# A change to a kernel

A Trainium2 kernel in Tile for eight cores. Each change is traced through the code before it is run; then its result is given, and at the end why.

## The inputs

From the reference program:

~~~python
D_MODEL = 1024
BATCH = 1
SEQ = 1024
DEPTH = 1
N_META = 16
BLOCK = 128
FRONT = BLOCK
BR_WIDTH = D_MODEL // 2
N_BRANCH = 4
HG_HEADS = 4
HG_DK = BR_WIDTH // HG_HEADS
SB_HEADS = 8
SB_DH = BR_WIDTH // SB_HEADS
POOL_WINDOWS = (2, 4, 8, 16)
POOL_GROUP = BR_WIDTH // len(POOL_WINDOWS)
CONV_WIDTH = 3
D_FF = 4 * D_MODEL
N_SPLIT = 11
IN_COLS = N_SPLIT * BR_WIDTH + N_BRANCH * D_MODEL
EPS = 1e-6
kernel_name = "hybrid_hgrn2_pool_stickbreak_shortconv"
F32 = jnp.float32
_drawn_inputs = setup_float32
def setup_float32(seed: int = 0) -> dict:
    key = jax.random.key(0)
    ks = jax.random.split(key, 16)
    def nrm(k, shape, fan_in):
        return jax.random.normal(k, shape, F32) * (fan_in ** -0.5)
    def gain(k, shape, s=0.02):
        return 1.0 + s * jax.random.normal(k, shape, F32)
    return {
        "x": jax.random.normal(ks[0], (BATCH, SEQ, D_MODEL), F32),
        "meta_tokens": jax.random.normal(ks[1], (N_META, D_MODEL), F32),
        "lb_logits": 0.5 * jax.random.normal(ks[2], (DEPTH, BR_WIDTH), F32),
        "norm1_g": gain(ks[3], (DEPTH, D_MODEL)),
        "w_in": nrm(ks[4], (DEPTH, D_MODEL, IN_COLS), D_MODEL),
        "hg_norm_g": gain(ks[5], (DEPTH, BR_WIDTH)),
        "pool_w": nrm(ks[6], (DEPTH, len(POOL_WINDOWS), POOL_GROUP, POOL_GROUP), POOL_GROUP),
        "pool_scale": gain(ks[7], (DEPTH, BR_WIDTH), 0.1),
        "conv_w": nrm(ks[8], (DEPTH, CONV_WIDTH, BR_WIDTH), CONV_WIDTH),
        "w_branch": nrm(ks[9], (DEPTH, N_BRANCH, BR_WIDTH, D_MODEL), BR_WIDTH),
        "w_o": nrm(ks[10], (DEPTH, D_MODEL, D_MODEL), D_MODEL),
        "norm2_g": gain(ks[11], (DEPTH, D_MODEL)),
        "w_up": nrm(ks[12], (DEPTH, D_MODEL, D_FF), D_MODEL),
        "w_down": nrm(ks[13], (DEPTH, D_FF, D_MODEL), D_FF),
        "final_norm_g": gain(ks[14], (D_MODEL,)),
    }
def setup_float32(seed=0):
    import zlib
    import numpy as np
    out = dict(_drawn_inputs(seed))
    spreads = {}
    factors = {'meta_tokens': 2.864,
     'norm1_g': 2.753,
     'hg_norm_g': 64.0,
     'norm2_g': 11.296,
     'final_norm_g': 8.246,
     'pool_scale': 4.47}
    for name, (base, spread) in spreads.items():
        noise = np.random.default_rng([zlib.crc32(name.encode()), seed]).standard_normal(out[name].shape)
        drawn = base * np.exp(spread * noise) if base else spread * noise
        out[name] = __import__('jax').numpy.asarray(drawn.astype(out[name].dtype))
    for name, factor in factors.items():
        out[name] = (out[name] * factor).astype(out[name].dtype)
    return out
def setup_inputs():
    return {k: jnp.asarray(v).astype(jnp.bfloat16) for k, v in setup_float32(0).items()}
~~~

## The kernel

This version passes the check below. Parts that the changes do not touch are left out, as marked.

~~~python
import numpy as np
import ml_dtypes
import concourse.bass as bass
from concourse import mybir
from concourse.replica_groups import PhysicalAddress, get_dma_mask_from_physical, logical_to_physical_core_id
ACT = mybir.ActivationFunctionType
ALU = mybir.AluOpType
BF = mybir.dt.bfloat16
F32 = mybir.dt.float32
GROUPS = [list(range(8))]
EPS = 1e-6
LEVELS = (32, 16, 8, 4, 2, 1)
WINDOWS = (2, 4, 8, 16)
LATER = 150
DEPTH = 4
C_ID = 0
C_PAR = C_ID + 128
C_M = C_PAR + 128
C_BAND = C_M + 448
C_HB = C_BAND + 128
C_SUF = C_HB + 512
C_CHI = C_SUF + 128
C_SUFB = C_CHI + 2
C_ONE = C_SUFB + 128
C_FUT = C_ONE + 128
C_MASK = C_FUT + 128
C_SEL = C_MASK + 896
C_N = C_SEL + 64
def _tables():
    t = np.zeros((8, 128, C_N), np.float32)
    i = np.arange(128)
    for pid in range(8):
        p, h = pid // 2, pid % 2
        w = WINDOWS[p]
        for tl in range(64):
# ... lines 36 to 45 left out
            for c in range(8):
                q, o = c // 2, 64 * (c % 2) + tl
                for a in range(tl - w + 1, tl + 1):
                    if a < 0:
                        t[pid, 16 * c + 16 + a, C_HB + 128 * q + o] = 1.0 / w
                    elif q == 0:
                        t[pid, 64 * (c % 2) + a, C_BAND + o] += 1.0 / w
                if q == 0:
# ... lines 54 to 68 left out
        for l, s in enumerate(LEVELS):
            m = (i[:, None] // (2 * s) == i[None, :] // (2 * s)) & (i[:, None] % (2 * s) < s) & (i[None, :] % (2 * s) >= s)
            t[pid, :, C_MASK + l * 128:C_MASK + (l + 1) * 128] = m
        t[pid, :, C_MASK + 768:C_MASK + 896] = np.eye(128)
    return t.astype(ml_dtypes.bfloat16)
def input_shard_spec():
    return {}
def kernel(tc, ins, outs):
    nc = tc.nc
    out = outs[0]
    pid = nc.partition_id()
    pair = pid // 2
    half = pid % 2
    tabs = nc.inline_tensor(_tables(), "mixer_tables")
    w_in = ins["w_in"][0].rearrange("(k p) f -> p k f", p=128)
    x = ins["x"][0]
    def a2a(stream, *pairs):
        with tc.collective(replica_groups=GROUPS, shared_outs=[d[:] for d, _ in pairs], sems=1, stream=stream) as cc:
            (recv,) = cc.sems
            inc = 0
            for d, s in pairs:
                inc += cc.remote_dma_broadcast_einops(d[:], s[:], remote_sem=recv, rearrange="R p S f -> S p R f")
            cc.wait_inc(recv, inc, acquire=[d[:] for d, _ in pairs])
    def after(later, earlier, sync=False):
        cls = mybir.DependencyClass.Sync if sync else mybir.DependencyClass.NoSync
        tc.add_manual_dep(later.ins, earlier.ins.name, mybir.DependencyInfo(cls, mybir.DependencyReason.DATA), reason="order")
    from contextlib import ExitStack
    with ExitStack() as es:
        cp = es.enter_context(tc.sbuf_pool(name="const", bufs=1))
        wp = es.enter_context(tc.sbuf_pool(name="wts", bufs=2))
        pp = es.enter_context(tc.psum_pool(name="mm", bufs=3))
        pt = es.enter_context(tc.psum_pool(name="tp", bufs=2))
        pgp = es.enter_context(tc.psum_pool(name="gt", bufs=1))
        pa = es.enter_context(tc.psum_pool(name="acc", bufs=2))
        ct = cp.tile([128, C_N], BF, name="ct")
        vrow = cp.tile([8, 128], BF, name="vrow")
        vrow2 = cp.tile([13, 128], BF, name="vrow2")
        fg = cp.tile([128, 1024], BF, name="fg")
        vcol = cp.tile([128, 21], F32, name="vcol")
        neghalf = cp.tile([128, 1], F32, name="neghalf")
        g_recv = cp.tile([128, 8, 512], BF, name="g_recv")
        b_recv = [cp.tile([128, 8, 64], BF, name=f"b_recv{i}") for i in range(3)]
        xr = cp.tile([128, 1024], BF, name="xr")
        s_recv = cp.tile([128, 8, 128], BF, name="s_recv")
        wbr = ins["w_branch"][0]
        wo_r = ins["w_o"][0].rearrange("(k p) d -> p k d", p=128)
        wu_r = ins["w_up"][0].rearrange("(k p) f -> p k f", p=128)
        wd_r = ins["w_down"][0].rearrange("(k p) d -> p k d", p=128)
        flight = []
        gate_by = []
        def piece(dst, src, limit):
            ld = nc.sync.dma_start(out=dst, in_=src)
            while gate_by:
                after(ld, gate_by.pop(), sync=True)
            if limit:
                if len(flight) >= DEPTH:
                    after(ld, flight[-DEPTH], sync=True)
                flight.append(ld)
        def slot(pool, rows, tag="wslot", bufs=None, limit=True):
            t = pool.tile([128, 8, 1024], BF, name="wslot", tag=tag, bufs=bufs)
            for k in range(8):
                piece(t[:, k:k + 1, :], rows(k), limit)
            return t
        def up_slot(pool, q, tag="wslot", bufs=None):
            t = pool.tile([128, 8, 1024], BF, name="wslot", tag=tag, bufs=bufs)
            for v in range(4):
                for w in range(2):
                    piece(t[:, 4 * w:4 * w + 4, 256 * v:256 * v + 256], wu_r[:, 4 * w:4 * w + 4, 1024 * q + 256 * v:1024 * q + 256 * v + 256], True)
            return t
        ident = ct[:, C_ID:C_ID + 128]
        with ExitStack() as e1:
            ep = e1.enter_context(tc.sbuf_pool(name="early", bufs=1))
            sp = e1.enter_context(tc.sbuf_pool(name="p1", bufs=1))
            rp = e1.enter_context(tc.sbuf_pool(name="ring", bufs=2))
            e2t = wp.tile([128, 2048], F32, name="e2t", tag="e2", bufs=1)
            fl = e2t[:, 0:1152].rearrange("p (j c) -> p j c", j=9)
            early = [wp.tile([128, 8192], BF, name=f"early{v}", tag=f"u{v}", bufs=1) for v in range(2)]
            hO = early[0][:, 0:4096].rearrange("p (k t) -> p k t", k=8)
            w_tc = early[0][:, 4096:6656].rearrange("p (k c) -> p k c", k=8)
# ... lines 148 to 154 left out
            hA = sp.tile([128, 9 * 1024 + 64], BF, name="hA")
            hS = hA[:, 0:9216].rearrange("p (r k t) -> p r k t", r=9, k=8)
            w_gt = sp.tile([128, 8, 512], BF, name="w_gt")
            w_pool = sp.tile([128, 128], BF, name="w_pool")
            xall = wp.tile([128, 8, 1024], BF, name="xall", tag="xs", bufs=1)
            ctr = tabs[bass.ds(pid, 1), :, :].rearrange("o p c -> (o p) c")
            def wload(dst, seg, width, idx):
                nc.sync.dma_start(out=dst, in_=w_in[:, :, bass.ds(idx * width + 512 * seg, width)])
            def xload(r):
                nc.sync.dma_start(out=xall[:, r, :], in_=x[128 * r:128 * r + 128, :])
            xload(0)
            xload(1)
            nc.sync.dma_start(out=ct[:, 0:128], in_=ctr[:, 0:128])
            nc.sync.dma_start(out=vrow[0:8, :], in_=ins["norm1_g"][0].rearrange("(k p) -> k p", p=128))
            wload(w_tc[:, :, 0:64], 7, 64, pid)
            xload(2)
            wload(w_tc[:, :, 64:192], 2, 128, pair)
            xload(3)
            nc.sync.dma_start(out=ct[:, 128:256], in_=ctr[:, 128:256])
            wload(w_tc[:, :, 192:320], 1, 128, pair)
            xload(4)
            nc.sync.dma_start(out=xm[:], in_=ins["meta_tokens"][:, :])
            xload(5)
            xload(6)
            wload(w_qk[:, :, 0:64], 5, 64, pid)
            wload(w_qk[:, :, 64:128], 6, 64, pid)
            xload(7)
            nc.sync.dma_start(out=ct[:, 256:C_N], in_=ctr[:, 256:C_N])
            nc.sync.dma_start(out=vrow2[0:8, :], in_=ins["norm2_g"][0].rearrange("(k p) -> k p", p=128))
            nc.sync.dma_start(out=vrow2[8:9, :], in_=ins["hg_norm_g"][0:1, bass.ds(pair * 128, 128)])
            nc.sync.dma_start(out=vrow2[9:10, :], in_=ins["pool_scale"][0:1, bass.ds(pair * 128, 128)])
            nc.sync.dma_start(out=vrow2[10:13, :], in_=ins["conv_w"][0][:, bass.ds(pair * 128, 128)])
            for n, seg in ((0, 0), (4, 10), (2, 8), (3, 9)):
                wload(w_own[:, n], seg, 128, pair)
            wload(w_p[:, :, :], 4, 128, pair)
            wload(w_own[:, 1], 3, 128, pair)
            nc.sync.dma_start(out=w_pool[:], in_=ins["pool_w"][0][bass.ds(pair, 1)].rearrange("o c d -> (o c) d"))
            nc.sync.dma_start(out=w_gt[:], in_=w_in[:, :, bass.ds(pid * 512 + 5632, 512)])
            def branch_slot(m):
                return slot(wp, lambda k: wbr[2 * m + k // 4, 128 * (k % 4):128 * (k % 4) + 128].rearrange("(k p) d -> p k d", p=128), limit=False)
            w_b1 = branch_slot(1)
            w_b0 = branch_slot(0)
            nc.sync.dma_start(out=fg[:], in_=ins["final_norm_g"][:].unsqueeze(0).to_broadcast([128, 1024]))
            w_u = []
            vv_w = rp.tile([128, 512], BF, name="vv_w", tag="am")
            b_send = [sp.tile([128, 8, 64], BF, name=f"b_send{i}") for i in range(3)]
            nc.gpsimd.memset(neghalf[:], -0.5)
            warm = pgp.tile([128, 512], F32, name="warm", tag="gt")
            nc.vector.memset(vv_w[:], 0.0)
            tails = {}
            def chain(inst, eng):
                if eng in tails:
                    after(inst, tails[eng])
                tails[eng] = inst
                return inst
            def keep_warm(n):
                for _ in range(n):
                    chain(nc.tensor.matmul(warm[:], vv_w[:, 0:128], vv_w[:], start=True, stop=True), "pe")
            keep_warm(9)
            vip = sp.tile([128, 8, 128], BF, name="vip")
            vv = sp.tile([128, 8, 128], BF, name="vv")
            vv_m = sp.tile([128, 2, 64], BF, name="vv_m")
            vip_m = sp.tile([16, 128], BF, name="vip_m")
            qT = sp.tile([128, 1024], BF, name="qT")
            kT = sp.tile([128, 1040], BF, name="kT")
            future = sp.tile([128, 1040], BF, name="future")
            keeps = [sp.tile([128, 1042], F32, name=f"keep{v}") for v in range(2)]
            gbc = vcol[:, 0:8].unsqueeze(2).to_broadcast([128, 8, 128])
            class Norm:
                def __init__(self, src, rows, dst):
                    self.src, self.rows, self.dst = src, rows, dst
                def square(self):
                    self.ss = rp.tile([128, 1], F32, name="ss", tag="ss", bufs=3)
                    chain(nc.scalar.activation(xr[0:self.rows, :], self.src, ACT.Square, accum_out=self.ss[0:self.rows]), "act")
                def mean(self):
                    r = self.rows
                    m = self.ms = rp.tile([128, 1], F32, name="ms", tag="ms", bufs=3)
                    chain(nc.vector.tensor_scalar(m[0:r], self.ss[0:r], 1.0 / 1024, EPS, ALU.mult, ALU.add), "dve")
                def power(self):
                    r = self.rows
                    self.rs = rp.tile([128, 1], F32, name="rs", tag="rs", bufs=3)
                    chain(nc.gpsimd.tensor_tensor(self.rs[0:r], self.ms[0:r], neghalf[0:r, 0:1], ALU.pow), "pool")
                def scale(self):
                    r = self.rows
                    self.hb = ep.tile([128, 1152], BF, name="hb", tag="hb", bufs=2)[:, 0:1024]
                    chain(nc.vector.tensor_scalar(self.hb[0:r], self.src, self.rs[0:r], None, ALU.mult), "dve")
                def turn(self):
                    r = self.rows
                    self.tp = pt.tile([128, 8, 128], BF, name="tpA", tag="tp")
                    for k in range(8):
                        chain(nc.tensor.transpose(self.tp[:, k, 0:r], self.hb[0:r, 128 * k:128 * k + 128], ident[0:r, 0:r]), "pe")
                def evac(self):
                    r = self.rows
                    chain(nc.vector.tensor_tensor(self.dst, self.tp[:, :, 0:r], gbc[:, :, 0:r], ALU.mult), "dve")
            kt = sp.tile([128, 9, 128], BF, name="kt")
            sig_k = []
            par = ct[:, C_PAR:C_PAR + 128].rearrange("p (a b) -> p a b", a=2)
            bps = {}
            def block(b, c0=0, c1=320):
                rows = 16 if b < 0 else 128
                if b not in bps:
                    bps[b] = pp.tile([128, 512], F32, name="psB", tag="mm")
                ps = bps[b]
                for k in range(8):
                    lhs = hS[:, 0, k, 112:128] if b < 0 else hS[:, b + 1, k, :]
                    chain(nc.tensor.matmul(ps[0:rows, c0:c1], lhs, w_tc[:, k, c0:c1], start=(k == 0), stop=(k == 7)), "pe")
            def spread(b):
                rows = 16 if b < 0 else 128
                ps = bps[b]
                if b < 0:
                    vtmp, vsrc0 = vv_m[0:16], vmt[0:16, 8, :]
                    chain(nc.scalar.copy(vip_m[:], ps[0:16, 64:192]), "act")
                    chain(nc.scalar.activation(kt[0:16, 8, :], ps[0:16, 192:320], ACT.Sigmoid, scale=-1.0), "act")
                    chain(nc.scalar.copy(fl[0:16, 8, :], ps[0:16, 192:320]), "act")
                else:
                    vtmp, vsrc0 = vv[:, b, :].rearrange("p (a b) -> p a b", a=2), vmt[:, b, :]
                    sig_k.append(chain(nc.scalar.activation(kt[:, b, :], ps[:, 192:320], ACT.Sigmoid, scale=-1.0), "act"))
                    chain(nc.scalar.copy(fl[:, b, :], ps[:, 192:320]), "act")
                    chain(nc.scalar.copy(vip[:, b, :], ps[:, 64:192]), "act")
                chain(nc.scalar.copy(vsrc0, ps[0:rows, 0:64]), "act")
                chain(nc.gpsimd.tensor_tensor(vtmp, vsrc0.unsqueeze(1).to_broadcast([rows, 2, 64]), par[0:rows], ALU.mult), "pool")
            def qk(b0, n, between=None):
                ps = pp.tile([128, 512], F32, name="psQ", tag="mm")
                for k in range(8):
                    if between and k == 4:
                        between()
                    rhs = hS[:, 0, k, 112:128] if b0 < 0 else hS[:, b0 + 1:b0 + 5, k, :]
                    chain(nc.tensor.matmul(ps[:, 0:n], w_qk[:, k, :], rhs, start=(k == 0), stop=(k == 7)), "pe")
                c0 = 0 if b0 < 0 else 16 + 128 * b0
                if b0 >= 0:
                    nc.scalar.copy(qT[0:64, c0 - 16:c0 - 16 + n], ps[0:64, 0:n])
                nc.vector.tensor_copy(kT[0:64, c0:c0 + n], ps[64:128, 0:n])
            def win(off):
                return hA[:, bass.ds(off, 1024)].rearrange("p (k t) -> p k t", k=8)
            sb_out = sp.tile([128, 8, 128], BF, name="sb_out")
            sbp = {}
            def stick(i):
                pe = lambda inst: chain(inst, "pe")
                W = 16 + 128 * (i + 1)
                o0 = 1040 - W
                keep = keeps[i % 2]
                am = rp.tile([128, 1040], BF, name="am", tag="am")
                at = rp.tile([128, 9, 128], BF, name="at", tag="at")
                sgs = []
                for lo_, hi_ in ((0, 400), (400, 912), (912, 1040)):
# ... lines 300 to 302 left out
                    zp = pp.tile([128, 512], F32, name="zp", tag="mm")
                    pe(nc.tensor.matmul(zp[:, 0:hi_ - lo_], qT[:, 128 * i:128 * i + 128], kT[:, lo_:hi_], start=True, stop=True))
                    sgs.append(nc.scalar.activation(keep[:, o0 + lo_:o0 + hi_], zp[:, 0:hi_ - lo_], ACT.Sigmoid, scale=-0.125))
                    if i == 7 and lo_ == 400:
                        yield sgs
                        sgs = []
                yield sgs
                dve = nc.vector.tensor_tensor_scan(keep[:, o0:1040][:, ::-1], keep[:, o0:1040][:, ::-1], future[:, o0:1040][:, ::-1], 1.0, ALU.mult, ALU.max)
                sub = (nc.vector if i > 5 else nc.gpsimd).tensor_tensor(am[:, 0:W], keep[:, o0 + 1:1041], keep[:, o0:1040], ALU.subtract)
                if i > 3:
                    chain(dve, "dve")
                    if i > 5:
                        chain(sub, "dve")
                yield
                tp = pt.tile([128, 8, 128], BF, name="tpS", tag="tp")
                for j in range(i + 1):
                    pe(nc.tensor.transpose(tp[:, j, :], am[:, 16 + 128 * j:144 + 128 * j], ident))
                if i < 7:
                    pe(nc.tensor.transpose(tp[:, i + 1, :], am[:, 0:128], ident))
                    (nc.vector.tensor_copy if i == 3 else nc.scalar.copy)(at[:, 0:i + 2, :], tp[:, 0:i + 2, :])
                else:
                    tpm = pt.tile([128, 8, 128], BF, name="tpM", tag="tp")
                    pe(nc.tensor.transpose(tpm[:, 0, :], am[:, 0:128], ident))
                    nc.scalar.copy(at[:, 0:8, :], tp[:])
                    nc.vector.tensor_copy(at[:, 8, :], tpm[:, 0, :])
                yield
                if i in (0, 7):
                    sbp[0] = pa.tile([128, 512], F32, name="oS", tag="acc")
                op = sbp[0]
                o = op[:, 128 * (i % 4):128 * (i % 4) + 128]
                for j in range(i + 1):
                    pe(nc.tensor.matmul(o, vv[:, j, :], at[:, j, :], start=(j == 0), stop=False))
                pe(nc.tensor.matmul(o, vv_m[:].rearrange("p a b -> p (a b)"), at[:, i + 1, :], start=False, stop=True))
                if i in (3, 4):
                    sbp[1] = (nc.vector.tensor_copy if i == 3 else nc.scalar.copy)(sb_out[:, i // 4 * 4:i // 4 * 4 + 4, :], op[:].rearrange("p (a b) -> p a b", a=4))
                yield
            st = [stick(i) for i in range(8)]
            def own_copy(r):
                nc.vector.tensor_copy(hO[:, :, 64 * r:64 * r + 64], win(half * 64 + 1024 * (r + 1))[:, :, 0:64])
                nc.vector.tensor_copy(hH[:, :, r, :], win(half * 960 + (1024 * (r + 1) + 48 - 960))[:, :, 0:16])
            N = [Norm(xall[:, b, :], 128, hS[:, b + 1]) for b in range(8)]
            N.insert(5, Norm(xm[:], 16, hS[:, 0, :, 112:128]))
            def zeros():
                chain(nc.gpsimd.memset(hS[:, 0, :, 0:112], 0.0), "pool")
                chain(nc.vector.memset(future[:, 0:912], 0.0), "dve")
                chain(nc.gpsimd.memset(fl[:, 8, :], 0.0), "pool")
                chain(nc.gpsimd.memset(vv_m[:], 0.0), "pool")
                chain(nc.vector.memset(qT[64:128, :], 0.0), "dve")
                chain(nc.vector.memset(kT[64:128, :], 0.0), "dve")
                chain(nc.gpsimd.memset(hA[:, 9216:9280], 0.0), "pool")
                for v in range(2):
                    chain(nc.gpsimd.memset(keeps[v][:, 1040:1042], 1.0), "pool")
            warm_sig = cp.tile([128, 1], F32, name="warm_sig")
            chain(nc.scalar.activation(warm_sig[:], neghalf[:], ACT.Sigmoid), "act")
            steps = """
                Z S0 M0 P0 S1 C0 M1 P1 T0 V C1 E0 T1 W S2 M2 P2 B0a C2 E1 T2 S3 M3 P3 B1a E2 B0b B1b C3 T3 S4 M4 P4 C4
                S5 X0 B2 E3 M5 P5 C5 T4 S6 M6 P6 B3 S7 X1 E4 C6 T5 S8 X2 E5 M7 P7 C7 Q X3 E6 M8 P8 C8 B4 T7 B5 T8 X4 Bm E7 E8 X5 Xm
            """
            for step in steps.split():
                op, a = step[0], step[1:]
                if op == "S":
                    N[int(a)].square()
                elif op == "M":
                    N[int(a)].mean()
                elif op == "P":
                    N[int(a)].power()
                elif op == "C":
                    N[int(a)].scale()
                elif op == "T":
                    N[int(a)].turn()
                elif op == "E":
                    N[int(a)].evac()
                elif op == "W":
                    keep_warm(2)
                elif op == "Q":
                    qk(0, 512, N[6].turn)
                elif op == "Z":
                    zeros()
                elif op == "V":
                    vps = pa.tile([128, 8, 128], BF, name="vps", tag="acc")
                    chain(nc.tensor.transpose(vps[:, 0, 0:8], vrow[:], ident[0:8, 0:8]), "pe")
                    chain(nc.vector.tensor_copy(vcol[:, 0:8], vps[:, 0, 0:8]), "dve")
                elif op == "B":
                    b = -1 if a == "m" else int(a[0])
                    block(b, *{"a": (0, 192), "b": (192, 320)}.get(a[1:], ()))
                else:
                    spread(-1 if a == "m" else int(a))
            chain(nc.gpsimd.tensor_copy(future[:, 912:1040], ct[:, C_FUT:C_FUT + 128]), "pool")
            qk(-1, 16)
            def go(*which):
                for w in which:
                    r = next(st[w])
                    if r:
                        sig_k.extend(r)
            block(6)
            go(0, 1, 0)
            spread(6)
            block(7)
            go(1, 2)
            spread(7)
            for r in range(8):
                own_copy(r)
            qk(4, 512, lambda: go(0))
            go(2, 1, 0, 3, 3, 2, 1)
            nc.sync.dma_start(out=xr[:], in_=x[bass.ds(pid * 128, 128), :])
            vps2 = pt.tile([128, 8, 128], BF, name="vps2", tag="tp")
            nc.tensor.transpose(vps2[:, 0, 0:13], vrow2[:], ident[0:13, 0:13])
            nc.vector.tensor_copy(vcol[:, 8:21], vps2[:, 0, 0:13])
            chi = cp.tile([128, 2], F32, name="chi")
            nc.vector.tensor_copy(chi[:], ct[:, C_CHI:C_CHI + 2])
            def own(n, view, width):
                ps = pp.tile([128, 512], F32, name="psO", tag="mm")
                for k in range(8):
                    m_ = nc.tensor.matmul(ps[:, 0:width], w_own[:, n, k, :], view(k), start=(k == 0), stop=(k == 7))
                    chain(m_, "pe")
                return ps
            full = lambda k: hO[:, k, :]
            halo = lambda k: hH[:, k, :, 14:16]
            hq = sp.tile([128, 512], BF, name="hq")
            hk = sp.tile([128, 512], BF, name="hk")
            hg = sp.tile([128, 512], BF, name="hg")
            i_own = sp.tile([128, 4, 128], BF, name="i_own")
            def conv_pool():
                cv = sp.tile([128, 8, 66], BF, name="cv")
                u = sp.tile([128, 8, 66], BF, name="u")
# ... lines 428 to 431 left out
                for view, lo_, w_ in ((full, 2, 64), (halo, 0, 2)):
                    ph = own(2, view, 8 * w_)
                    dve(nc.vector.tensor_tensor(u[:, :, lo_:lo_ + w_], ph[:, 0:8 * w_].rearrange("p (a b) -> p a b", a=8), cv[:, :, lo_:lo_ + w_], ALU.mult))
                yield
                pb_ = own(3, full, 512)
                yield
                vO = sp.tile([128, 5, 128], BF, name="vO")
                for n in range(2):
                    pv = pp.tile([128, 512], F32, name="pv", tag="mm")
# ... lines 441 to 449 left out
                y0 = rp.tile([128, 8, 64], F32, name="y0", tag="f32", bufs=2)
                y1 = rp.tile([128, 8, 64], F32, name="y1", tag="f32", bufs=2)
                nc.scalar.activation(y0[:], u[:, :, 2:66], ACT.Copy, scale=vcol[:, 20:21])
                dve(nc.vector.scalar_tensor_tensor(y1[:], u[:, :, 1:65], vcol[:, 19:20], y0[:], ALU.mult, ALU.add))
                dve(nc.vector.scalar_tensor_tensor(y0[:], u[:, :, 0:64], vcol[:, 18:19], y1[:], ALU.mult, ALU.add))
                dve(nc.vector.tensor_tensor(b_send[2][:].rearrange("p a b -> p (a b)"), pb_[:], y0[:].rearrange("p a b -> p (a b)"), ALU.mult))
                yield
                pu = pp.tile([128, 512], F32, name="pu", tag="mm")
# ... lines 458 to 461 left out
                uT = sp.tile([128, 512], BF, name="uT", tag="usq")
                nc.scalar.copy(uT[:], pu[:])
                yield
                py = pp.tile([128, 512], F32, name="py", tag="mm")
                pe(nc.tensor.matmul(py[:], w_pool[:], uT[:], start=True, stop=True))
                nc.scalar.activation(b_send[1][:].rearrange("p a b -> p (a b)"), py[:], ACT.Copy, scale=vcol[:, 17:18])
                a2a("b", (b_recv[2], b_send[2]), (b_recv[1], b_send[1]))
                yield
            xs2 = wp.tile([128, 8, 1024], BF, name="xs2", tag="xs", bufs=1)
# ... lines 471 to 473 left out
            def gates():
                for r in range(8):
                    pg = (pp.tile([128, 512], F32, name="pg", tag="mm") if r in (3, 5, 7) else pgp.tile([128, 512], F32, name="pg", tag="gt"))
                    for k in range(8):
                        chain(nc.tensor.matmul(pg[:], hS[:, r + 1, k, :], w_gt[:, k, :], start=(k == 0), stop=(k == 7)), "pe")
                        if k == 7:
                            tanhs.append(nc.scalar.activation(g_send[:, r, :], pg[:], ACT.Sigmoid))
                        yield
            tanhs = []
            gate_steps = gates()
            def fill(n):
                for _ in range(n):
                    next(gate_steps, None)
            def go(which):
                if which > 3:
                    sigs(next(st[which]) or [])
                else:
                    next(st[which])
            sel = ct[:, C_SEL:C_SEL + 64]
            exps = []
            def sigs(insts):
                for i_ in insts:
                    for e_ in exps:
                        after(i_, e_)
            pe = lambda inst: chain(inst, "pe")
            dve = lambda inst: chain(inst, "dve")
            hq_ps = own(0, full, 512)
            for c0, c1 in ((0, 4), (4, 9)):
                sp_i = nc.scalar.activation(hi[:, c0:c1], fl[:, c0:c1], ACT.Softplus, scale=-1.0)
                for s in sig_k:
                    after(sp_i, s)
            nc.vector.tensor_copy(hq[:], hq_ps[:])
            es_ = ep.tile([128, 9, 128], BF, name="es_", tag="hb", bufs=2)
# ... lines 507 to 509 left out
            E = sp.tile([128, 7, 512], BF, name="E")
            hg_ps = pa.tile([128, 512], F32, name="psG", tag="acc")
            hg_k = iter(range(8))
            def hg_step(n=1):
                for _ in range(n):
                    k = next(hg_k)
                    pe(nc.tensor.matmul(hg_ps[:], w_own[:, 1, k, :], hO[:, k, :], start=(k == 0), stop=(k == 7)))
            for j in range(8):
                pd_ = pp.tile([128, 512], F32, name="pe", tag="mm")
                pe(nc.tensor.matmul(pd_[:, 0:448], hi[:, j, :], ct[:, C_M:C_M + 448], start=True, stop=True))
                exps.append(nc.scalar.activation(E[:, :, 64 * j:64 * j + 64], pd_[:, 0:448].rearrange("p (l t) -> p l t", l=7), ACT.Exp, scale=-1.0))
                if j == 3:
                    go(3)
                elif 0 < j < 7:
                    hg_step()
            suf = [ct[:, C_SUF:C_SUF + 128], ct[:, C_SUFB:C_SUFB + 128]]
            for q in range(2):
                pd_ = pp.tile([128, 512], F32, name="pes", tag="mm")
# ... lines 528 to 531 left out
                else:
                    hg_step()
                exps.append(nc.scalar.activation(es_[:, 4 * q:4 * q + 4, :], pd_[:].rearrange("p (a b) -> p a b", a=4), ACT.Exp, scale=-1.0))
            pd_ = pp.tile([128, 512], F32, name="pem", tag="mm")
            pe(nc.tensor.matmul(pd_[0:16, 0:128], ct[:, C_SUFB + 64:C_SUFB + 80], hi[:, 0, :], start=True, stop=False))
            pe(nc.tensor.matmul(pd_[0:16, 0:128], ct[0:16, C_SUF:C_SUF + 16], hi[0:16, 8, :], start=False, stop=True))
            exps.append(nc.scalar.activation(es_[0:16, 8, :], pd_[0:16, 0:128], ACT.Exp, scale=-1.0))
            pd = pp.tile([128, 512], F32, name="pd", tag="mm")
            for j in range(7):
                for v in range(2):
                    pe(nc.tensor.matmul(pd[:, j:j + 1], hi[:, j + v, :], ct[:, C_CHI + v:C_CHI + v + 1], start=(v == 0), stop=(v == 1)))
            dec = sp.tile([128, 7], F32, name="dec")
            exps.append(nc.scalar.activation(dec[:], pd[:, 0:7], ACT.Exp, scale=-1.0))
            psI = pp.tile([128, 512], F32, name="psI", tag="mm")
            for j in range(8):
                r, c = 64 * (j % 2), 128 * (j // 2)
                pe(nc.tensor.matmul(psI[r:r + 64, c:c + 128], sel, vip[:, j, :], start=True, stop=True))
            psK = pp.tile([128, 512], F32, name="psK", tag="mm")
# ... lines 550 to 555 left out
            kh2 = sp.tile([128, 2, 8, 128], BF, name="kh2")
            khm = sp.tile([16, 128], BF, name="khm")
            for q in range(2):
                dve(nc.vector.tensor_tensor(es_[:, 4 * q:4 * q + 4, :], kt[:, 4 * q:4 * q + 4, :], es_[:, 4 * q:4 * q + 4, :], ALU.mult))
            for q in (1, 0):
                dve(nc.vector.tensor_scalar(kh2[:, q], es_[:, 0:8, :], chi[:, q:q + 1], None, ALU.mult))
            dve(nc.vector.tensor_tensor(khm[:], kt[0:16, 8, :], es_[0:16, 8, :], ALU.mult))
            dve(nc.vector.tensor_copy(hk[:], psK[:]))
            dve(nc.vector.tensor_copy(i_own[:].rearrange("p a b -> p (a b)"), psI[:]))
            s_own = sp.tile([128, 8, 128], BF, name="s_own")
            s_f = [sp.tile([128, 128], F32, name="s_f", tag="s_f", bufs=3) for _ in range(8)]
            QK = E
            qb = E[:, 6, :]
            v = lambda a, s: a.rearrange("p (g two s) -> p g two s", two=2, s=s)
            for l, s in enumerate(LEVELS):
                (nc.gpsimd if l < 3 else nc.vector).tensor_tensor(v(QK[:, l, :], s)[:, :, 1, :], v(E[:, l, :], s)[:, :, 1, :], v(hq[:], s)[:, :, 1, :], ALU.mult)
            nc.vector.tensor_tensor(qb, E[:, 6, :], hq[:], ALU.mult)
            ups = [pa.tile([128, 512], F32, name="up_", tag="acc") for _ in range(2)]
            for j in range(8):
# ... lines 575 to 581 left out
            for j in range(8):
                o = ups[j // 4][:, 128 * (j % 4):128 * (j % 4) + 128]
                if j == 0:
                    dve(nc.vector.tensor_copy(s_f[0][:], o))
                else:
                    dve(nc.vector.scalar_tensor_tensor(s_f[j][:], s_f[j - 1][:], dec[:, j - 1:j], o, ALU.mult, ALU.add))
                nc.scalar.copy(s_own[:, j, :], s_f[j][:])
                if j < 6:
                    l, s = j, LEVELS[j]
                    dve(nc.vector.tensor_tensor(v(QK[:, l, :], s)[:, :, 0, :], v(E[:, l, :], s)[:, :, 0, :], v(hk[:], s)[:, :, 0, :], ALU.mult))
            oT = pa.tile([128, 512], F32, name="oH", tag="acc")
            pms = {}
            def scores(pr):
                c0 = 128 * pr
                pm = pms[pr] = sp.tile([128, 7, 128], BF, name="pm", tag="pm", bufs=2)
                for g, ls in enumerate(((0, 1, 2, 3), (4, 5, 6))):
                    sc = pp.tile([128, 512], F32, name="sc", tag="mm")
                    for n, l in enumerate(ls):
                        a = QK[:, l, c0:c0 + 128] if l < 6 else hk[:, c0:c0 + 128]
                        b = QK[:, l, c0:c0 + 128] if l < 6 else hq[:, c0:c0 + 128]
                        pe(nc.tensor.matmul(sc[:, 128 * n:128 * n + 128], a, b, start=True, stop=True))
                    w = 128 * len(ls)
                    dve(nc.vector.tensor_tensor(pm[:, ls[0]:ls[-1] + 1, :].rearrange("p a b -> p (a b)"), sc[:, 0:w],
                                                ct[:, C_MASK + 128 * ls[0]:C_MASK + 128 * ls[0] + w], ALU.mult))
            def intra(pr):
                c0 = 128 * pr
                for l in range(7):
                    pe(nc.tensor.matmul(oT[:, c0:c0 + 128], i_own[:, pr, :], pms[pr][:, l, :], start=(l == 0), stop=False))
                for q in range(2):
                    pe(nc.tensor.matmul(oT[:, c0 + 64 * q:c0 + 64 * q + 64], s_own[:, 2 * pr + q, :], qb[:, c0 + 64 * q:c0 + 64 * q + 64],
                                        start=False, stop=(q == 1)))
# ... lines 613 to 616 left out
            for step in plan.split():
                op, a = step[0], step[1:]
                if op == "f":
                    fill(int(a))
                elif op == "a":
                    scores(int(a))
                elif op == "i":
                    intra(int(a))
                elif op == "b":
                    next(st[int(a)])
                elif op.isdigit():
                    go(int(op))
                else:
                    next(side)
            pbs = {}
            def branch(n, hf):
                cs = slice(512 * hf, 512 * hf + 512)
                ppool, ptag = {(1, 1): (pgp, "gt"), (3, 0): (pa, "acc"), (1, 0): (pa, "acc")}.get((n, hf), (pp, "mm"))
                pb = pbs[n, hf] = ppool.tile([128, 512], F32, name="pb", tag=ptag)
                wt = (w_b0, w_b1)[n // 2]
                for k in range(4):
                    if n == 2:
                        lhs = s_sum[:, k, :]
                    else:
                        lhs = b_recv[{0: 0, 1: 1, 3: 2}[n]][:, 2 * k:2 * k + 2, :].rearrange("p a b -> p (a b)")
                    pe(nc.tensor.matmul(pb[:], lhs, wt[:, 4 * (n % 2) + k, cs], start=(k == 0), stop=(k == 3)))
            sq = sp.tile([128, 512], BF, name="sq", tag="usq")
            nc.scalar.activation(sq[:], oT[:], ACT.Square)
            fill(4)
            pn = pp.tile([128, 512], F32, name="pn", tag="mm")
            for pr in range(4):
                pe(nc.tensor.matmul(pn[:, pr:pr + 1], sq[:, 128 * pr:128 * pr + 128], ct[:, C_ONE:C_ONE + 1], start=True, stop=True))
            mso = rp.tile([128, 4], F32, name="mso", tag="ss", bufs=3)
            rsf = rp.tile([128, 4], F32, name="rsf", tag="ms", bufs=3)
            rsb = sp.tile([128, 2, 4], BF, name="rsb")
            nc.vector.tensor_scalar(mso[:], pn[:, 0:4], EPS, None, ALU.add)
            nc.gpsimd.tensor_tensor(rsf[:], mso[:], neghalf[:].to_broadcast([128, 4]), ALU.pow)
            nc.vector.tensor_copy(rsb[:, 0, :], rsf[:])
            nc.vector.tensor_tensor(rsb[:, 1, :], rsf[:], rsb[:, 0, :], ALU.subtract)
            fill(8)
            rso = pp.tile([128, 512], F32, name="rso", tag="mm")
# ... lines 658 to 660 left out
            og = rp.tile([128, 512], F32, name="og", tag="f32", bufs=2)
            nc.vector.scalar_tensor_tensor(og[:], oT[:], vcol[:, 16:17], hg[:], ALU.mult, ALU.mult)
            h_done = nc.vector.tensor_tensor(b_send[0][:].rearrange("p a b -> p (a b)"), og[:], rso[:], ALU.mult)
            a2a("s", (s_recv, sb_out))
            a2a("h", (b_recv[0], b_send[0]))
# ... lines 666 to 668 left out
        with ExitStack() as e2:
            dq = e2.enter_context(tc.sbuf_pool(name="p2w", bufs=4, reuse_waits="tile"))
            dp = e2.enter_context(tc.sbuf_pool(name="p2", bufs=1, reuse_waits="tile"))
            s_sum = dp.tile([128, 4, 128], BF, name="s_sum")
            w_oB = wp.tile([128, 4, 1024], BF, name="w_oB", tag="e2", bufs=1)
# ... lines 674 to 679 left out
            w_dn = [dq.tile([128, 8, 1024], BF, name="wslot", tag="wslot") for _ in range(2)]
            mixT = dp.tile([128, 8, 128], BF, name="mixT")
            x1 = dp.tile([128, 1024], F32, name="x1")
            junk2 = dp.tile([128, 1024], BF, name="junk2")
            ssp = dp.tile([128, 8], F32, name="ssp")
            nc.vector.tensor_tensor(s_sum[:], s_recv[:].rearrange("p (a two) t -> p a two t", two=2)[:, :, 0, :], s_recv[:].rearrange("p (a two) t -> p a two t", two=2)[:, :, 1, :], ALU.add)
            prods = dp.tile([128, 2, 4, 512], BF, name="prods")
            order = (3, 1, 2, 0)
            def turn(hf):
                tm = pt.tile([128, 8, 128], BF, name="mt", tag="tp")
                for dc in range(4):
                    chain(nc.tensor.transpose(tm[:, dc, :], prods[:, hf, 0, 128 * dc:128 * dc + 128], ident), "pe")
                nc.scalar.copy(mixT[:, 4 * hf:4 * hf + 4, :], tm[:, 0:4, :])
            tmf = []
            def turn_sum(n, first):
                if first:
                    tmf.append(pp.tile([128, 512], F32, name="mt", tag="mm"))
                for dc in range(4):
                    chain(nc.tensor.matmul(tmf[0][:, 128 * dc:128 * dc + 128], prods[:, 1, n, 128 * dc:128 * dc + 128], ident, start=(first and dc == 0), stop=(not first and dc == 3)), "pe")
                if not first:
                    nc.scalar.copy(mixT[:, 4:8, :], tmf[0][:].rearrange("p (a b) -> p a b", a=4))
            for hf in range(2):
                for n in order:
# ... lines 703 to 707 left out
                    if hf == 1 and n in (2, 0):
                        nc.vector.tensor_tensor(p, pb[:], g_recv[:, 2 * n + hf, :], ALU.mult)
                    else:
                        nc.scalar.copy(p, pb[:])
                        nc.vector.tensor_tensor(p, p, g_recv[:, 2 * n + hf, :], ALU.mult)
                    if n != 3 and (hf, n) != (1, 0):
                        nc.vector.tensor_tensor(p, p, prods[:, hf, order[order.index(n) - 1], :], ALU.add)
            w_dn += [wp.tile([128, 8, 1024], BF, name="wslot", tag="wslot") for _ in range(2)]
            for hf in range(2):
# ... lines 717 to 720 left out
            x1b = dp.tile([128, 1024], BF, name="x1b", tag="x1b")
            h2T = dp.tile([128, 8, 128], BF, name="h2T")
            g2 = vcol[:, 8:16].unsqueeze(2).to_broadcast([128, 8, 128])
            pos = {}
            def proj(hf, ks):
                cs = slice(512 * hf, 512 * hf + 512)
                if hf not in pos:
                    pos[hf] = pa.tile([128, 512], F32, name="po", tag="acc")
                for k in ks:
                    chain(nc.tensor.matmul(pos[hf][:], mixT[:, k, :], (xs2[:, 4 + k, cs] if k < 4 else w_oB[:, k - 4, cs]), start=(k == 0), stop=(k == 7)), "pe")
# ... lines 731 to 735 left out
            def resid(c):
                cs = slice(256 * c, 256 * c + 256)
                chain(nc.vector.tensor_tensor(x1b[:, cs], pos[c // 2][:, 256 * (c % 2):256 * (c % 2) + 256], xr[:, cs], ALU.add), "dve")
            tph = {}
            def turn_h(c):
                hf = c // 2
                if hf not in tph:
                    tph[hf] = pt.tile([128, 8, 128], BF, name="tpH", tag="tp")
                for k in (2 * c, 2 * c + 1):
                    chain(nc.tensor.transpose(tph[hf][:, k - 4 * hf, :], x1b[:, 128 * k:128 * k + 128], ident), "pe")
                if c % 2:
                    for k in (2 * c, 2 * c + 1):
                        chain(nc.scalar.activation(h2T[:, k, :], tph[hf][:, k - 4 * hf, :], ACT.Copy, scale=vcol[:, 8 + k:9 + k]), "act")
                else:
                    chain(nc.vector.tensor_tensor(h2T[:, 2 * c:2 * c + 2, :], tph[hf][:, 0:2, :], g2[:, 2 * c:2 * c + 2, :], ALU.mult), "dve")
            proj(0, range(4, 8))
            resid(0)
# ... lines 753 to 759 left out
            def squares():
                for hf in range(2):
                    cs = slice(512 * hf, 512 * hf + 512)
                    chain(nc.vector.tensor_tensor(x1[:, cs], pos[hf][:], xr[:, cs], ALU.add), "dve")
                    chain(nc.scalar.activation(junk2[:, cs], x1[:, cs], ACT.Square, accum_out=ssp[:, hf:hf + 1]), "act")
            def norm_scale(col, expo):
                nc.vector.tensor_tensor(ssp[:, col + 2:col + 3], ssp[:, col:col + 1], ssp[:, col + 1:col + 2], ALU.add)
                nc.vector.tensor_scalar(ssp[:, col + 2:col + 3], ssp[:, col + 2:col + 3], 1.0 / 1024, EPS, ALU.mult, ALU.add)
                if expo == -1:
                    nc.vector.reciprocal(ssp[:, col + 3:col + 4], ssp[:, col + 2:col + 3])
                else:
                    nc.gpsimd.tensor_tensor(ssp[:, col + 3:col + 4], ssp[:, col + 2:col + 3], neghalf[:, 0:1], ALU.pow)
                return ssp[:, col + 3:col + 4]
            aT = dp.tile([128, 32, 128], BF, name="aT")
            pus = {}
            def up(g, ks):
                if g not in pus:
                    pus[g] = pp.tile([128, 512], F32, name="pu_", tag="mm")
                for k, m in [(k, m) for k in ks for m in range(4)]:
                    c = 512 * g + 128 * m
                    chain(nc.tensor.matmul(pus[g][:, 128 * m:128 * m + 128], w_u[g // 2][:, k, c % 1024:c % 1024 + 128], h2T[:, k, :], start=(k == 0 and m == 0), stop=(k == 7 and m == 3)), "pe")
# ... lines 781 to 789 left out
            for g in range(8):
                up(g, range(4, 8) if g < 3 else range(8))
                pu_ = pus[g]
                rl = dp.tile([128, 512], BF, name="rl", tag="rl", bufs=2)
                nc.scalar.activation(rl[:], pu_[:], ACT.Relu)
                nc.vector.tensor_tensor(aT[:, 4 * g:4 * g + 4, :].rearrange("p a b -> p (a b)"), rl[:], rl[:], ALU.mult)
            for n, (c0, c1) in enumerate(((0, 512), (512, 896), (896, 1024))):
                cs = slice(c0, c1)
                dn = pa.tile([128, 512], F32, name="dn", tag="acc")
                for m in range(32):
                    nc.tensor.matmul(dn[:, 0:c1 - c0], aT[:, m, :], w_dn[m // 8][:, m % 8, cs], start=(m == 0), stop=(m == 31))
                nc.vector.scalar_tensor_tensor(x1[:, cs], dn[:, 0:c1 - c0], r2, x1[:, cs], ALU.mult, ALU.add)
                if n < 2:
                    nc.scalar.activation(junk2[:, cs], x1[:, cs], ACT.Square, accum_out=ssp[:, 4 + n:5 + n])
                else:
                    nc.vector.tensor_tensor_reduce(junk2[:, cs], x1[:, cs], x1[:, cs], 1.0 / 1024, ssp[:, 4:5], ALU.mult, ALU.add, ssp[:, 7:8])
                if n == 1:
                    nc.vector.tensor_tensor(ssp[:, 4:5], ssp[:, 4:5], ssp[:, 5:6], ALU.add)
                    nc.vector.tensor_scalar(ssp[:, 4:5], ssp[:, 4:5], 1.0 / 1024, EPS, ALU.mult, ALU.add)
            rs3 = ssp[:, 6:7]
            nc.gpsimd.tensor_tensor(rs3, ssp[:, 7:8], neghalf[:, 0:1], ALU.pow)
            of = dp.tile([128, 1024], BF, name="of", tag="x1b")
            oall = wp.tile([128, 4, 8, 256], BF, name="oall", tag="xs", bufs=1)
            nc.gpsimd.memset(oall[:], 0.0)
            for hf in range(4):
                cs = slice(256 * hf, 256 * hf + 256)
                nc.vector.scalar_tensor_tensor(of[:, cs], x1[:, cs], rs3, fg[:, cs], ALU.mult, ALU.mult)
            with tc.collective(replica_groups=GROUPS, shared_outs=[oall[:]], sems=4) as cc:
                for arm in tc.SwitchCoreId([mybir.EngineType.Pool]):
                    node, rank = int(arm) // 128, arm.logical % 8
                    first = arm.logical - rank
                    phys = [logical_to_physical_core_id(first + r, node) for r in range(8)]
# ... lines 822 to 834 left out
~~~

## The check

Each version is built for the chip and then run in the instruction-level simulator with its race detector on. The run must end, and the outputs must be finite and agree with the reference within bounds. A version can fail by a data race, a semaphore race, a deadlock, NaN or inf, wrong values, a read of memory that it has not written, or a refusal by the build. The simulator fills memory that was never written with NaN and refuses most reads of bytes that still belong to an earlier tile. Tile gives a tile its slot at its first write; tiles of one tag take their slots in the order in which the code first writes them, while other ready work may be reordered; a deadlock over slots is found when the kernel is built. The race detector takes semaphore waits and drains, with what follows from them, as order. Queue order serves between TensorE's matmuls and transposes, except in the row-tile case below; on another engine it does not order a compute instruction's write after an earlier compute instruction's read, whatever the distance. It also counts as data races, when nothing orders them, two engines on one PSUM bank and 32-partition quadrant, reads included; two matmuls from different row tiles of one tiling mode into one bank and quadrant; and two Pool instructions in which different Q7 cores both read or both write the same 16 partitions, the cores being counted from each operand's start partition. A wait on an engine's compute instruction covers its earlier compute instructions. Most reads of SBUF or PSUM bytes last written under another tensor's name are refused, padding included.

## Change 1, to the kernel above

~~~diff
--- before.py
+++ after.py
@@ -225,15 +225,11 @@
                     self.src, self.rows, self.dst = src, rows, dst
                 def square(self):
                     self.ss = rp.tile([128, 1], F32, name="ss", tag="ss", bufs=3)
-                    chain(nc.scalar.activation(xr[0:self.rows, :], self.src, ACT.Square, accum_out=self.ss[0:self.rows]), "act")
-                def mean(self):
-                    r = self.rows
-                    m = self.ms = rp.tile([128, 1], F32, name="ms", tag="ms", bufs=3)
-                    chain(nc.vector.tensor_scalar(m[0:r], self.ss[0:r], 1.0 / 1024, EPS, ALU.mult, ALU.add), "dve")
+                    chain(nc.scalar.activation(xr[0:self.rows, :], self.src, ACT.Square, scale=1.0 / 32, accum_out=self.ss[0:self.rows]), "act")
                 def power(self):
                     r = self.rows
                     self.rs = rp.tile([128, 1], F32, name="rs", tag="rs", bufs=3)
-                    chain(nc.gpsimd.tensor_tensor(self.rs[0:r], self.ms[0:r], neghalf[0:r, 0:1], ALU.pow), "pool")
+                    chain(nc.gpsimd.scalar_tensor_tensor(self.rs[0:r], self.ss[0:r], EPS, neghalf[0:r, 0:1], ALU.add, ALU.pow), "pool")
                 def scale(self):
                     r = self.rows
                     self.hb = ep.tile([128, 1152], BF, name="hb", tag="hb", bufs=2)[:, 0:1024]
@@ -355,15 +351,13 @@
             warm_sig = cp.tile([128, 1], F32, name="warm_sig")
             chain(nc.scalar.activation(warm_sig[:], neghalf[:], ACT.Sigmoid), "act")
             steps = """
-                Z S0 M0 P0 S1 C0 M1 P1 T0 V C1 E0 T1 W S2 M2 P2 B0a C2 E1 T2 S3 M3 P3 B1a E2 B0b B1b C3 T3 S4 M4 P4 C4
-                S5 X0 B2 E3 M5 P5 C5 T4 S6 M6 P6 B3 S7 X1 E4 C6 T5 S8 X2 E5 M7 P7 C7 Q X3 E6 M8 P8 C8 B4 T7 B5 T8 X4 Bm E7 E8 X5 Xm
+                Z S0 P0 S1 C0 P1 T0 V C1 E0 T1 W S2 P2 B0a C2 E1 T2 S3 P3 B1a E2 B0b B1b C3 T3 S4 P4 C4
+                S5 X0 B2 E3 P5 C5 T4 S6 P6 B3 S7 X1 E4 C6 T5 S8 X2 E5 P7 C7 Q X3 E6 P8 C8 B4 T7 B5 T8 X4 Bm E7 E8 X5 Xm
             """
             for step in steps.split():
                 op, a = step[0], step[1:]
                 if op == "S":
                     N[int(a)].square()
-                elif op == "M":
-                    N[int(a)].mean()
                 elif op == "P":
                     N[int(a)].power()
                 elif op == "C":
~~~

### Trace

1. The diff, hunk by hunk.
 - Hunk 1a: `square` gains `scale=1.0 / 32` on the ScalarE Square. It writes junk to `xr` and the sum to `ss` (ring, tag "ss", 3 slots, [128,1] fp32).
 - Hunk 1b: `mean` goes, and with it the "ms" tile of each Norm and a VectorE `tensor_scalar`.
 - Hunk 1c: `power` changes from a Pool `tensor_tensor` over `ms` and `neghalf` to a Pool `scalar_tensor_tensor` over `ss`, the immediate `EPS` and `neghalf`.
 - Hunk 2: the M entries leave `steps` and the `elif op == "M"` arm goes.

2. Arithmetic of the scale. ScalarE computes `func(scale * in + bias)`, so Square gives (x/32)^2 = x^2/1024. The accumulator output adds the fp32 results along the row, so `ss` now holds the mean of squares over 1024 columns. The old `mean` formed ss/1024 + EPS. The new Pool line forms (ss + EPS) and raises it to `neghalf` = -0.5. With in0 = `ss`, scalar = EPS, in1 = `neghalf`, op0 = add and op1 = pow, the argument order matches the passing `nc.vector.scalar_tensor_tensor(y1[:], u[:, :, 1:65], vcol[:, 19:20], y0[:], ALU.mult, ALU.add)`. The value equals the old one up to fp32 rounding, since 1/32 is a power of two. Could `xr` now hold scaled values that something reads? The first later read is in `resid`, after `nc.sync.dma_start(out=xr[:], ...)` refills it whole. The scaled junk never reaches a result.

3. Row counts, first, middle and last trip. N[0] has 128 rows: `ss[0:128]`, `neghalf[0:128, 0:1]`, `rs[0:128]`, all [128,1]. N[5] is the inserted `Norm(xm[:], 16, ...)`: all three operands are [16,1] at partition 0. N[8] is block 7 with 128 rows again. Shapes agree in every trip. Written by whom before the first read: `ss` by the ACT accumulator over the same rows, `neghalf` by `nc.gpsimd.memset(neghalf[:], -0.5)`. Nothing unwritten is read.

4. Waits that left with `mean`. The old path was ACT `ss` -> DVE `ms` -> Pool `rs` -> DVE `hb`. The new path is ACT `ss` -> Pool `rs` -> DVE `hb`. The Pool read of `ss` is a tracked access of a pool tile, so the ACT-to-Pool wait is generated as the ACT-to-DVE one was. `rs` to `scale` is unchanged. The `chain` calls add edges only within one engine, and the DVE chain merely loses a link: for instance C0's predecessor becomes the last DVE memset of `zeros`, where it was M0. Closed, no race here.

5. Slots of tag "ss", three of them. First writes run S0, S1, S2, S3, and so on. S3 takes slot 0 and needs the last reader of N[0]'s `ss`, now P0. The string has `S0 P0 S1 C0 P1 ... S2 P2 ... S3`, so P0 comes long before S3. S8 needs P5; the string gives `P5 C5 T4 S6 P6 B3 S7 X1 E4 C6 T5 S8`, P5 before. Tag "rs": P3 needs C0 done, and C0 stands before P1. P8 needs C5, which stands directly after P5. No cycle arises. `mso` later shares "ss" with [128,4] fp32 and waits on the last P; that is a forward wait.

6. Tag "ms" after removal. Its only remaining user is `rsf = rp.tile([128, 4], F32, name="rsf", tag="ms", bufs=3)`. The slot size is the maximum over the tag, which is this tile's size as before; its first write is the Pool `tensor_tensor` into `rsf`, and its readers follow. No stale name is involved and space does not grow.

7. A parse check on the step string. After the edit no M token remains except `Bm` and `Xm`, whose first letters are B and X; they are handled by `a == "m"`. Does a bare "M" fall into the final `else: spread(...)`? None is left, so no. The order S_n before P_n before C_n before T_n holds for n = 0 (`S0 P0 ... C0 ... T0`), n = 4 (`S4 P4 C4 ... T4`) and n = 8 (`S8 ... P8 C8 ... T8`); P reads `self.ss` and C reads `self.rs`, both assigned.

8. Pool neighbours. The first P0 stands after the Pool memsets of `zeros`; both its inputs and its output start at partition 0, so core k reads and writes its own partitions 16k to 16k+15. `neghalf` is written by an earlier Pool memset from the same start partition, so the same core writes and reads each partition. For the 16-row case only core 0 has data. No two different cores meet on a group. Memory: `ss`, `rs` and `neghalf` are all SBUF, so the rule that GpSimd cannot touch PSUM is kept.

9. Legality of the new instruction on its engine. Is `scalar_tensor_tensor` with `ALU.pow` accepted on Pool? Every printed Pool compute line is a `memset`, a `tensor_copy` or a `tensor_tensor`. Each pow in the kernel is `nc.gpsimd.tensor_tensor(..., ALU.pow)` against the tile `neghalf`. A scalar exponent would have spared the pows that tile: in `norm_scale` VectorE applies the multiply and the EPS add, and in its `else` arm Pool then runs only a two-tensor pow. The same split stands at `mso` and `rsf`, where `mso` is read from PSUM and so needs VectorE anyway. All `scalar_tensor_tensor` lines in the printed part sit on `nc.vector`. This pattern is what a kernel would show if Pool took pow only in the two-tensor form.

10. Weighing that evidence. The Trainium skill's GPSIMD page describes Pool instructions as found by opcode in a table of functions on the Q7 cores, so an opcode without an entry there has nothing to run; whether `scalar_tensor_tensor` has one the skill does not say. It names `tensor_tensor`, `memset`, `tensor_copy` and `iota` for the engine, and names `scalar_tensor_tensor` only among VectorE instructions. The form is therefore new to this engine and unproven by any printed line, while the two-tensor pow is proven. Left open, as the one unsupported access of the change.

11. If accepted, the remaining numbers. For N[0] a row of x has mean square near 1, so `ss` is near 1 and `rs` near 1; for meta rows the factor 2.864 gives about 8.2 and `rs` near 0.35. No zero base meets the pow, since EPS is added first. hb = src * rs as before.

12. Weighing. Dataflow, slots, order, shapes and values all close. The single risk is certain on every schedule if it is real: the build refuses `scalar_tensor_tensor` on Pool, met before any simulation. Against it stands the plain structure of the instruction, fp32 [P,1] operands in SBUF with an arithmetic pair of operations. The riskiest new access is the Pool line in `power`; its values are closed by step 2, its engine form by no printed line. The forecast leans slightly to a refusal by the build.

Verdict before the run: the build refuses it (chance of passing: 46 in 100).

### Result

The version was refused by the build.

~~~text
ValueError: I-237: Engine Pool is invalid for TensorScalarPtr instruction. Must be DVE. A scalar_tensor_tensor runs only on the Vector engine (DVE), and the compiler refuses the program. Use nc.vector.scalar_tensor_tensor
~~~

## Trying a fix

Step 9 found this fault. The message refuses on Pool the instruction that `nc.gpsimd.scalar_tensor_tensor` in `power` becomes. The repair must add `EPS` there without VectorE, so two Pool `tensor_tensor` instructions replace it, in the form already proven.

~~~diff
--- before.py
+++ after.py
@@ -106,5 +106,6 @@
         fg = cp.tile([128, 1024], BF, name="fg")
         vcol = cp.tile([128, 21], F32, name="vcol")
-        neghalf = cp.tile([128, 1], F32, name="neghalf")
+        powc = cp.tile([128, 2], F32, name="powc")
+        neghalf = powc[:, 0:1]
         g_recv = cp.tile([128, 8, 512], BF, name="g_recv")
         b_recv = [cp.tile([128, 8, 64], BF, name=f"b_recv{i}") for i in range(3)]
@@ -200,4 +201,5 @@
             b_send = [sp.tile([128, 8, 64], BF, name=f"b_send{i}") for i in range(3)]
             nc.gpsimd.memset(neghalf[:], -0.5)
+            nc.gpsimd.memset(powc[:, 1:2], EPS)
             warm = pgp.tile([128, 512], F32, name="warm", tag="gt")
             nc.vector.memset(vv_w[:], 0.0)
@@ -230,5 +232,7 @@
                     r = self.rows
                     self.rs = rp.tile([128, 1], F32, name="rs", tag="rs", bufs=3)
-                    chain(nc.gpsimd.scalar_tensor_tensor(self.rs[0:r], self.ss[0:r], EPS, neghalf[0:r, 0:1], ALU.add, ALU.pow), "pool")
+                    self.ms = rp.tile([128, 1], F32, name="ms", tag="ms", bufs=3)
+                    chain(nc.gpsimd.tensor_tensor(self.ms[0:r], self.ss[0:r], powc[0:r, 1:2], ALU.add), "pool")
+                    chain(nc.gpsimd.tensor_tensor(self.rs[0:r], self.ms[0:r], neghalf[0:r, 0:1], ALU.pow), "pool")
                 def scale(self):
                     r = self.rows
~~~

Both Pool lines are fp32 SBUF `tensor_tensor` from partition 0, each core on its own partitions, so the refusal has no line left. The constant tile grows from 4 to 8 bytes per partition, within its padding; tag "ms" keeps three slots. The pow waits for the add, and that wait also covers earlier Pool reads. What remains is a fault of the change that the refusal hid, such as a shifted schedule or a left-out use of `neghalf`; that weighs little. Chance of passing: 86 in 100.

The patched version passed the check.

The run confirms that the build accepts the two Pool `tensor_tensor` lines and that the outputs stay in bounds; it was not run on a chip. The patch cures the fault and gives up the single Pool instruction and the freed "ms" tiles. "must add `EPS` there without VectorE" is too strong: a VectorE add before the pow would serve, giving up the relief of VectorE. Packing `powc` was not tested alone.

## Why change 1 failed

The deciding rule, that a `scalar_tensor_tensor` runs only on the Vector engine, comes from the message. It is a rule about the instruction form and not about `ALU.pow`, so the refusal depends on no schedule, shape or value.

Before the change `mean` did the multiply and the EPS add with `nc.vector.tensor_scalar`, and Pool ran only a `tensor_tensor` with `ALU.pow`.

On a chip. The build refuses this version, so no program exists and nothing reaches a chip.

The trace in hindsight. Step 9 decided it: it observed that every `scalar_tensor_tensor` in the printed part sits on `nc.vector` and that Pool's pow appears only as a two-tensor form. Step 10 left the form open, and the message settles that doubt. Both steps rested on an inference from usage.

The usage that step 9 lists is that of the kernel before the change, and there it holds, the line `sub = (nc.vector if i > 5 else nc.gpsimd).tensor_tensor(...)` included. Step 5 is loose on `mso`: in the printed code it is the tenth tile of tag "ss", so by that step's own rotation over three slots it takes the slot of N[6] and waits on P6, not on the last P; nothing in the result turns on this. Step 9 goes too far in saying that `mso` needs VectorE anyway: its input `pn` lies in PSUM, which excludes Pool, but ScalarE can also read PSUM and add a constant. The result does not turn on this either.

The patched version keeps the scaled Square, which bears out the arithmetic of step 2.

To carry over. When a change fuses operations into another instruction on a different engine, check that this engine accepts that instruction form; operands and dataflow that fit do not show it, and a two-tensor pow on Pool does not imply `scalar_tensor_tensor` there.
